# A change to a kernel

A Trainium2 kernel in Tile for eight cores. Each change is traced through the code before it is run; then its result is given, and at the end why.

## The inputs

From the reference program:

~~~python
D_MODEL = 1024
BATCH = 1
SEQ = 2048
DEPTH = 1
HG_HEADS = 8
HG_DK = 128
HG_DV = D_MODEL // HG_HEADS
HG_CHUNK = 64
RET_HEADS = 8
RET_DV = D_MODEL // RET_HEADS
RET_DK = RET_DV // 2
RET_CHUNK = 128
ROPE_BASE = 10000.0
EPS = 1e-6
HG_Q = HG_HEADS * HG_DK
HG_V = HG_HEADS * HG_DV
RET_Q = RET_HEADS * RET_DK
RET_V = RET_HEADS * RET_DV
SPLITS = [HG_Q, HG_Q, HG_V, HG_V, RET_Q, RET_Q, RET_V, RET_V, D_MODEL, D_MODEL]
D_IN = sum(SPLITS)
kernel_name = "hybrid_hgrn2_retention_gated_block"
_drawn_inputs = setup_float32
def setup_float32(seed: int = 0) -> dict:
    key = jax.random.key(0)
    ks = jax.random.split(key, 12)
    f32 = jnp.float32
    x = jax.random.normal(ks[0], (BATCH, SEQ, D_MODEL), f32)
    c = jax.random.normal(ks[1], (BATCH, D_MODEL), f32)
    norm_g = 1.0 + 0.05 * jax.random.normal(ks[2], (DEPTH, D_MODEL), f32)
    w_ada = 0.5 * D_MODEL ** -0.5 * jax.random.normal(ks[3], (DEPTH, D_MODEL, 3 * D_MODEL), f32)
    b_ada = 0.02 * jax.random.normal(ks[4], (DEPTH, 3 * D_MODEL), f32)
    w_in = D_MODEL ** -0.5 * jax.random.normal(ks[5], (DEPTH, D_MODEL, D_IN), f32)
    hg_lb_logits = 0.5 * jax.random.normal(ks[6], (DEPTH + 1, HG_Q), f32)
    hg_norm_g = 1.0 + 0.05 * jax.random.normal(ks[7], (DEPTH, HG_V), f32)
    ret_norm_g = 1.0 + 0.05 * jax.random.normal(ks[8], (DEPTH, RET_V), f32)
    w_out = D_MODEL ** -0.5 * jax.random.normal(ks[9], (DEPTH, D_MODEL, D_MODEL), f32)
    final_g = 1.0 + 0.05 * jax.random.normal(ks[10], (D_MODEL,), f32)
    return {"x": x, "c": c, "norm_g": norm_g, "w_ada": w_ada, "b_ada": b_ada,
            "w_in": w_in, "hg_lb_logits": hg_lb_logits, "hg_norm_g": hg_norm_g,
            "ret_norm_g": ret_norm_g, "w_out": w_out, "final_g": final_g}
def setup_float32(seed=0):
    import zlib
    import numpy as np
    out = dict(_drawn_inputs(seed))
    spreads = {}
    factors = {'norm_g': 4.096, 'b_ada': 3.833, 'hg_lb_logits': 8.0, 'hg_norm_g': 8.0, 'ret_norm_g': 8.0}
    for name, (base, spread) in spreads.items():
        noise = np.random.default_rng([zlib.crc32(name.encode()), seed]).standard_normal(out[name].shape)
        drawn = base * np.exp(spread * noise) if base else spread * noise
        out[name] = __import__('jax').numpy.asarray(drawn.astype(out[name].dtype))
    for name, factor in factors.items():
        out[name] = (out[name] * factor).astype(out[name].dtype)
    return out
def setup_inputs():
    return {k: jnp.asarray(v).astype(jnp.bfloat16) for k, v in setup_float32(0).items()}
~~~

## The kernel

This version passes the check below.

~~~python
import numpy as np
import ml_dtypes
import concourse.bass as bass
from concourse import mybir
BF = mybir.dt.bfloat16
F32 = mybir.dt.float32
U16 = mybir.dt.uint16
A = mybir.AluOpType
AF = mybir.ActivationFunctionType
D, L, P = 1024, 2048, 128
NB, CB = 4, 4
EPS = 1e-6
GROUP = [list(range(8))]
LEVELS = (1, 2, 4, 8, 16, 32, 64)
def input_shard_spec():
    return {"c": (None, ("core_a", "core_b", "hbm")), "w_ada": (None, ("core_a", "core_b", "hbm"), None)}
def _tables():
    pos = np.arange(L, dtype=np.float64)
    inv = 1.0 / (10000.0 ** np.linspace(0.0, 1.0, 32))
    ang = pos[:, None] * inv[None, :]
    cs = np.stack([np.cos(ang), np.sin(ang)])
    cs = cs.reshape(2, 16, P, 32).transpose(2, 0, 1, 3)
    rot = np.zeros((8, P, 2, 16, 2, 32))
    gam = np.zeros((8, P, 1), np.float32)
    i = np.arange(P, dtype=np.float64)
    for h in range(8):
        g = 1.0 - 2.0 ** (-5.0 - h)
        rot[h, :, :, :, 0, :] = cs * (g ** (i + 1))[:, None, None, None]
        rot[h, :, :, :, 1, :] = cs * (g ** -(i + 1) * 64.0 ** -0.5)[:, None, None, None]
        gam[h] = g ** 128
    s = np.arange(P)[:, None]
    masks = np.zeros((P, 7 * 64 + P + P), np.uint16)
    for li, c in enumerate(LEVELS):
        t = np.array([u for u in range(P) if (u // c) % 2 == 1])[None, :]
        masks[:, li * 64:(li + 1) * 64] = (s // (2 * c) == t // (2 * c)) & ((s // c) % 2 == 0)
    masks[:, 448:448 + P] = np.eye(P)
    masks[:, 448 + P:] = s <= np.arange(P)[None, :]
    return (rot.reshape(8, P, 2048).astype(ml_dtypes.bfloat16), gam, masks,
            np.eye(P).astype(ml_dtypes.bfloat16))
def kernel(tc, ins, outs):
    nc = tc.nc
    ET = mybir.EngineType
    with tc.manual_schedule(engines={ET.PE, ET.DVE, ET.Activation, ET.Pool, ET.SP}):
        _kernel(tc, nc, ins, outs[0])
def _kernel(tc, nc, ins, out):
    V, S, G, T = nc.vector, nc.scalar, nc.gpsimd, nc.tensor
    rot_np, gam_np, mask_np, eye_np = _tables()
    rot_d = nc.inline_tensor(rot_np, name="rot_tab")
    gam_d = nc.inline_tensor(gam_np, name="gam_tab")
    mask_d = nc.inline_tensor(mask_np, name="mask_tab")
    eye_d = nc.inline_tensor(eye_np, name="eye_tab")
    with tc.sbuf_pool(name="const", bufs=1) as cp, \
            tc.sbuf_pool(name="work", bufs=2) as wp, \
            tc.psum_pool(name="psum", bufs=2) as pp:
        def ptile(tag, shape=(P, 512), dt=F32, bufs=2):
            return pp.tile(list(shape), dt, tag=tag, name=tag, bufs=bufs)
        def const(name, shape, dt=BF):
            return cp.tile(list(shape), dt, name=name)
        eye = const("eye", [P, P])
        rows = const("rows", [34, P])
        xt = [const(f"xt{j}", [P, D]) for j in range(2)]
        wada = const("wada", [P, 3 * D])
        W = const("W", [P, 8, 1152])
        wout = const("wout", [P, 8, D])
        rot = const("rot", [P, 2, 16, 64])
        gam = const("gam", [P, 1], F32)
        masks = const("masks", [P, 704], U16)
        gnrm = const("gnrm", [P, 2, P])
        fing = const("fing", [P, D])
        mhalf = const("mhalf", [P, 16], F32)
        ones = const("ones", [P, P])
        warm = const("warm", [P, 512])
        mall = const("mall", [P, 8, 16], F32)
        gall = const("gall", [P, 8, 8], F32)
        hTp = [const(f"hTp{j}", [P, 2, 8, 8, 64]) for j in range(2)]
        hT = [hTp[b // 2][:, b % 2] for b in range(NB)]
        mrecv = [const(f"mrecv{j}", [P, 8, P]) for j in range(2)]
        orecv = [const(f"orecv{j}", [P, 8, D]) for j in range(2)]
        csl32 = const("csl32", [P, 3], F32)
        csl = const("csl", [P, 1])
        ccol = const("ccol", [P, 1])
        S.dma_start(out=ccol[:], in_=ins["c"].rearrange("o p -> p o"))
        S.dma_start(out=wada[:, 0:2048], in_=ins["w_ada"][0, :, 0:2048])
        pid = nc.sync.partition_id()
        SP = nc.sync
        def load_x(j, h):
            SP.dma_start(out=xt[j][64 * h:64 * h + 64, :],
                         in_=ins["x"][0, bass.ds(pid * 64 + 512 * (2 * j + h), 64), :])
        wi = ins["w_in"][0].rearrange("(k p) n -> p k n", p=P)
        def loadw(dst, src, n):
            SP.dma_start(out=W[:, :, dst:dst + n], in_=wi[:, :, bass.ds(pid * n + src, n)])
        def hold(ap):
            V.memset(ap, 0.0)
        load_x(0, 0)
        load_x(0, 1)
        SP.dma_start(out=eye[:], in_=eye_d[:, :])
        loadw(128, 1024, 128)
        SP.dma_start(out=rows[0:24, :], in_=ins["b_ada"].rearrange("o (k p) -> (o k) p", p=P))
        SP.dma_start(out=rows[24:32, :], in_=ins["norm_g"].rearrange("o (k p) -> (o k) p", p=P))
        SP.dma_start(out=rows[32:34, :], in_=ins["hg_lb_logits"][:, bass.ds(pid * 128, 128)])
        loadw(0, 0, 128)
        loadw(256, 2048, 128)
        V.memset(warm[:], 0.0)
        V.memset(mhalf[:], -0.5)
        V.memset(ones[:], 1.0)
        S.activation(csl32[:, 2:3], mhalf[:, 0:1], AF.Sigmoid)
        def dummy(n):
            pw = ptile("st", bufs=1)
            for _ in range(n):
                T.matmul(pw[:], ones[:], warm[:], start=True, stop=True)
        dummy(6)
        S.activation(csl32[:, 0:1], ccol[:], AF.Sigmoid)
        V.tensor_tensor(csl[:], ccol[:], csl32[:, 0:1], A.mult)
        mpart = const("mpart", [P, 24], F32)
        amod = const("amod", [P, 24], F32)
        gate = const("gate", [P, D])
        snd = [const(f"snd{b}", [P, 8, 64]) for b in range(NB)]
        xsq = const("xsq", [P, D])
        xn = [const(f"xn{j}", [P, D]) for j in range(2)]
        xr = const("xr", [P, 4], F32)
        pt = ptile("tr", (P, 1024), BF, 1)
        cc_box = tc.collective(replica_groups=GROUP, sems=14, stream="all",
                               shared_outs=[mall[:], gall[:]] + hT + [t[:] for t in mrecv] + [t[:] for t in orecv])
        cc = cc_box.__enter__()
        def bcast(i, dst, src, pat, kw="repeat"):
            inc = cc.remote_dma_broadcast_einops(dst, src, remote_sem=cc.sems[i], **{kw: pat})
            cc.wait_inc(cc.sems[i], inc, acquire=[dst])
        RP, HP, AP_ = "R p f -> S p R f", "R p k f -> S p k R f", "R p S f -> S p R f"
        pm = ptile("proj")
        for n in range(16):
            T.matmul(pm[:, n:n + 1], wada[:, 128 * n:128 * n + 128], csl[:], start=True, stop=True)
        V.tensor_copy(mpart[:, 0:16], pm[:, 0:16])
        dummy(5)
        bcast(0, mall[:], mpart[:, 0:16], RP)
        def xnorm(j):
            S.activation(xsq[:], xt[j][:], AF.Square, accum_out=xr[:, j:j + 1])
            V.tensor_scalar(xr[:, j:j + 1], xr[:, j:j + 1], 1.0 / D, EPS, A.mult, A.add)
            G.tensor_tensor(xr[:, 2 + j:3 + j], xr[:, j:j + 1], mhalf[:, 0:1], A.pow)
            V.tensor_scalar(xn[j][:], xt[j][:], xr[:, 2 + j:3 + j], None, A.mult)
        def xtrans(j):
            px = ptile("lev", (P, 1024), BF)
            for k in range(8):
                T.transpose(px[:, 128 * k:128 * k + 128], xn[j][:, 128 * k:128 * k + 128], eye[:])
            return px[:].rearrange("p (k h i) -> p k h i", k=8, h=2)
        xnorm(0)
        px0 = xtrans(0)
        V.tensor_copy(snd[0][:, 0:4], px0[:, 0:4, 0, :])
        bcast(1, hT[0][:, 0:4], snd[0][:, 0:4], HP)
        S.copy(snd[0][:, 4:8], px0[:, 4:8, 0, :])
        bcast(2, hT[0][:, 4:8], snd[0][:, 4:8], HP)
        S.copy(snd[1][:], px0[:, :, 1, :])
        hold(W[0:1, 0, 384:385])
        loadw(384, 4096, 64)
        loadw(448, 4608, 64)
        loadw(512, 5120, 128)
        SP.dma_start(out=masks[:], in_=mask_d[:, :])
        load_x(1, 0)
        load_x(1, 1)
        T.transpose(pt[:, 0:34], rows[:], eye[0:34, 0:34])
        cols = const("cols", [P, 34], F32)
        V.tensor_copy(cols[:], pt[:, 0:34])
        lb = const("lb", [P, 4], F32)
        V.tensor_tensor(lb[:, 0:1], cols[:, 32:33], cols[:, 33:34], A.subtract)
        S.activation(lb[:, 1:2], lb[:, 0:1], AF.Sigmoid)
        S.activation(lb[:, 2:3], lb[:, 0:1], AF.Sigmoid, scale=-1.0)
        V.tensor_scalar(lb[:, 3:4], lb[:, 2:3], -1.0, None, A.mult)
        V.tensor_reduce(amod[:, 0:16], mall[:].rearrange("p r f -> p f r"), mybir.AxisListType.X, A.add)
        V.tensor_tensor(amod[:, 0:16], amod[:, 0:16], cols[:, 0:16], A.add)
        V.scalar_tensor_tensor(amod[:, 8:16], amod[:, 8:16], 1.0, cols[:, 24:32], A.add, A.mult)
        dummy(8)
        Asb = [const(f"Asb{i}", [P, CB, P]) for i in range(2)]
        qkr = [const(f"qkr{i}", [P, CB, 192]) for i in range(2)]
        for i in range(2):
            V.memset(Asb[i][:], 0.0)
            V.memset(qkr[i][:], 0.0)
        ofin = [const(f"ofin{j}", [P, D]) for j in range(2)]
        st = [dict() for _ in range(NB)]
        def projT(b, col):
            ps = ptile("proj")
            o4 = ps[:].rearrange("p (r i c) -> p c r i", r=2, c=CB)
            for k in range(8):
                T.matmul(o4, W[:, k, col:col + 128],
                         hT[b][:, k].rearrange("p (c r) i -> p c r i", r=2), start=(k == 0), stop=(k == 7))
                if k == 3:
                    yield None
            yield ps
        def projN(b, c, lo, hi):
            ps = ptile("proj")
            for k in range(8):
                T.matmul(ps[:, 0:hi - lo], hT[b][:, k].rearrange("p r i -> p (r i)")[:, 128 * c:128 * c + 128],
                         W[:, k, lo:hi], start=(k == 0), stop=(k == 7))
                if k == 3:
                    yield None
            yield ps
        def gen_qf(b):
            d = st[b]
            for ps in projT(b, 128):
                if ps is None:
                    yield
            sg = wp.tile([P, 512], F32, name="sg", bufs=1)
            S.activation(sg[:], ps[:], AF.Sigmoid)
            d["f"] = f = wp.tile([P, P, CB], F32, name="f")
            G.tensor_scalar(f[:].rearrange("p t c -> p (t c)"), sg[:], lb[:, 2:3], lb[:, 1:2], A.mult, A.add)
            d["kk"] = kk = wp.tile([P, P, CB], BF, name="kk")
            V.tensor_scalar(kk[:].rearrange("p t c -> p (t c)"), sg[:], lb[:, 3:4], lb[:, 2:3], A.mult, A.add)
            d["Tf"] = Tf = [f[:]]
            n = P
            for _ in range(7):
                n //= 2
                tf = wp.tile([P, n, CB], F32, name=f"tf{n}", bufs=(2 if n == 1 else 1))
                pr = Tf[-1].rearrange("p (n two) c -> p n two c", two=2)
                G.tensor_tensor(tf[:], pr[:, :, 0, :], pr[:, :, 1, :], A.mult)
                Tf.append(tf[:])
            yield
            for ps in projT(b, 0):
                if ps is None:
                    yield
            sq = wp.tile([P, 512], BF, name="sq", bufs=1)
            S.activation(sq[:], ps[:], AF.Sigmoid)
            d["q"] = q = wp.tile([P, P, CB], BF, name="q")
            V.tensor_tensor(q[:].rearrange("p t c -> p (t c)"), ps[:], sq[:], A.mult)
            d["Tb"] = Tb = []
            n = P
            for i in range(7):
                tb = wp.tile([P, n, CB], BF, name=f"tb{n}")
                S.copy(tb[:], Tf[i])
                Tb.append(tb[:])
                n //= 2
            yield
        def gen_v(b):
            d = st[b]
            d["vv"] = vv = wp.tile([P, CB, 384], BF, name="vv")
            for c in range(CB):
                for ps in projN(b, c, 256, 640):
                    if ps is None:
                        yield
                S.copy(vv[:, c, :], ps[:, 0:384])
                yield
            qk = vv[:, :, 128:256].rearrange("p c (a h d) -> p c a h d", a=2, h=2)
            m1 = wp.tile([P, CB, 2, 2, 32], BF, name="m1", bufs=1)
            m2 = wp.tile([P, CB, 2, 2, 32], BF, name="m2", bufs=1)
            qkr_ = qkr[b % 2]
            for hh in range(2):
                cs = [rot[:, w, CB * b:CB * b + CB, :].rearrange("p c (a d) -> p c a d", a=2) for w in range(2)]
                G.tensor_tensor(m1[:, :, :, hh, :], qk[:, :, :, hh, :], cs[0], A.mult)
                G.tensor_tensor(m2[:, :, :, hh, :], qk[:, :, :, hh, :], cs[1], A.mult)
            rv_ = qkr_[:, :, 0:128].rearrange("p c (a h d) -> p c a h d", a=2, h=2)
            G.tensor_tensor(rv_[:, :, :, 0, :], m1[:, :, :, 0, :], m2[:, :, :, 1, :], A.subtract)
            G.tensor_tensor(rv_[:, :, :, 1, :], m1[:, :, :, 1, :], m2[:, :, :, 0, :], A.add)
        def gen_g(b):
            d = st[b]
            sz = wp.tile([P, CB, 512], BF, name="sz", bufs=1)
            zz = wp.tile([P, CB, 256], BF, name="zz", bufs=1)
            d["gg"] = gg = wp.tile([P, CB, 256], BF, name="gg")
            for c in range(CB):
                for ps in projN(b, c, 640, 1152):
                    if ps is None:
                        yield
                S.activation(sz[:, c, :], ps[:], AF.Sigmoid)
                V.tensor_tensor(zz[:, c, :], ps[:, 0:256], sz[:, c, 0:256], A.mult)
                if c % 2:
                    cc = slice(c - 1, c + 1)
                    G.tensor_tensor(sz[:, cc, 256:512], sz[:, cc, 256:512],
                                    gnrm[:].rearrange("p a e -> p (a e)").unsqueeze(1).to_broadcast([P, 2, 256]), A.mult)
                    V.tensor_tensor(gg[:, cc], zz[:, cc], sz[:, cc, 256:512], A.mult)
                yield
        def gen_att(b):
            d = st[b]
            q, kk, Tf, Tb, vv = d["q"], d["kk"], d["Tf"], d["Tb"], d["vv"]
            qf = q[:].rearrange("p t c -> p (t c)")
            Ab = Asb[b % 2]
            qkr_ = qkr[b % 2]
            qkT = wp.tile([P, CB, 2, P], BF, name="qkT", bufs=1)
            sc = wp.tile([P, CB, P], BF, name="sc", bufs=1)
            kt = wp.tile([P, CB, P], BF, name="kt", bufs=1)
            def ret_t():
                pq = ptile("tr", (P, 1024), BF, 1)
                for c in range(CB):
                    T.transpose(pq[:, 256 * c:256 * c + 128], qkr_[:, c, 0:128], eye[:])
                    T.transpose(pq[:, 256 * c + 128:256 * c + 256], qkr_[:, c, 64:192], eye[:])
                S.copy(qkT[:].rearrange("p c a t -> p (c a t)"), pq[:])
            def ret_s():
                pscr = ptile("lev")
                for c in range(CB):
                    T.matmul(pscr[:, 128 * c:128 * c + 128], qkT[:, c, 1, :], qkT[:, c, 0, :], start=True, stop=True)
                V.tensor_tensor(sc[:], pscr[:].rearrange("p (c t) -> p c t", c=CB),
                                masks[:, 576:704].unsqueeze(1).to_broadcast([P, CB, P]), A.mult)
            def ret_u():
                pst = ptile("st", bufs=1)
                for c in range(CB):
                    T.matmul(pst[:, 128 * c:128 * c + 128], qkr_[:, c, 64:192], vv[:, c, 256:384], start=True, stop=True)
                d["R"] = Rn = wp.tile([P, CB, P], F32, name="Rn")
                d["Rb"] = Rb = wp.tile([P, CB, P], BF, name="Rb")
                for c in range(CB):
                    prev = Rn[:, c - 1] if c else (st[b - 1]["R"][:, CB - 1] if b else None)
                    if prev is None:
                        V.tensor_copy(Rn[:, 0], pst[:, 0:128])
                    else:
                        V.scalar_tensor_tensor(Rn[:, c], prev, gam[:, 0:1], pst[:, 128 * c:128 * c + 128], A.mult, A.add)
                S.activation(Rb[:], Rn[:], AF.Copy, scale=gam[:, 0:1])
            def outs(a, lhs, vo, lhs2, key):
                po = ptile("o")
                for c in range(CB):
                    first = b == 0 and c == 0
                    T.matmul(po[:, 128 * c:128 * c + 128], lhs(c), vv[:, c, vo:vo + 128], start=True, stop=first)
                    if not first:
                        T.matmul(po[:, 128 * c:128 * c + 128], lhs2(c), d[key][:, c - 1] if c else st[b - 1][key][:, CB - 1],
                                 start=False, stop=True)
                for c in range(CB):
                    S.activation(junk[:], po[:, 128 * c:128 * c + 128], AF.Square, accum_out=ss[:, a, c:c + 1])
                V.tensor_scalar(ss[:, a], ss[:, a], 1.0 / P, EPS, A.mult, A.add)
                G.tensor_tensor(rs[:, a], ss[:, a], mhalf[:, 0:CB], A.pow)
                return po
            def gated(a, po):
                for c in range(CB):
                    V.scalar_tensor_tensor(m_[:, a, c, :], po[:, 128 * c:128 * c + 128], rs[:, a, c:c + 1],
                                           d["gg"][:, c, 128 * a:128 * a + 128], A.mult, A.mult)
            ss = wp.tile([P, 2, CB], F32, name="ss")
            rs = wp.tile([P, 2, CB], F32, name="rs")
            junk = wp.tile([P, P], BF, name="junk")
            m_ = wp.tile([P, 2, CB, P], BF, name="m_", bufs=1)
            pd = ptile("lev")
            for c in range(CB):
                T.matmul(pd[:, 128 * c:128 * c + 128], kk[:, :, c], q[:, :, c], start=True, stop=True)
            V.tensor_tensor(qf, qf, Tb[0].rearrange("p t c -> p (t c)"), A.mult)
            V.copy_predicated(Ab[:], masks[:, 448:576].unsqueeze(1).to_broadcast([P, CB, P]),
                              pd[:].rearrange("p (c t) -> p c t", c=CB))
            yield 1
            for li, c2 in enumerate(LEVELS):
                qv = q[:].rearrange("p (n two w) c -> p n two w c", two=2, w=c2)
                kv = kk[:].rearrange("p (n two w) c -> p n two w c", two=2, w=c2)
                nb = 64 // c2
                pl_ = ptile("lev")
                for c in range(CB):
                    T.matmul(pl_[:, 64 * c:64 * c + 64].rearrange("p (n w) -> p n w", w=c2),
                             kk[:, :, c], qv[:, :, 1, :, c], start=True, stop=True)
                tbv = Tb[li].rearrange("p (n two) c -> p n two c", two=2)
                for dst, src in ((qv[:, :, 1], tbv[:, :, 0, :]), (kv[:, :, 0], tbv[:, :, 1, :])):
                    V.tensor_tensor(dst, dst, src.unsqueeze(2).to_broadcast([P, nb, c2, CB]), A.mult)
                Av = Ab[:].rearrange("p c (n two w) -> p c n two w", two=2, w=c2)
                if c2 == 64 or c2 == 1:
                    ov = Av[:, :, 0, 1, :] if c2 == 64 else Av[:, :, :, 1, 0]
                    V.copy_predicated(ov, masks[:, 64 * li:64 * li + 64].unsqueeze(1).to_broadcast([P, CB, 64]),
                                      pl_[:, 0:256].rearrange("p (c t) -> p c t", c=CB))
                else:
                    V.copy_predicated(
                        Av[:, :, :, 1, :],
                        masks[:, 64 * li:64 * li + 64].rearrange("p (n w) -> p n w", w=c2).unsqueeze(1).to_broadcast([P, CB, nb, c2]),
                        pl_[:, 0:256].rearrange("p (c n w) -> p c n w", c=CB, w=c2))
                yield 1
                if li == 1:
                    ret_t()
                    yield 1
                if li == 2:
                    ret_s()
                    ret_u()
                    yield 1
                if li == 3:
                    poB = outs(1, lambda c: sc[:, c, :], 256, lambda c: qkT[:, c, 0, :], "Rb")
                    yield 1
            pk = ptile("tr", (P, 1024), BF, 1)
            for c in range(CB):
                T.transpose(pk[:, 128 * c:128 * c + 128], kk[:, :, c], eye[:])
            S.copy(kt[:].rearrange("p c d -> p (c d)"), pk[:, 0:512])
            yield 1.5
            pst = ptile("st", bufs=1)
            for c in range(CB):
                T.matmul(pst[:, 128 * c:128 * c + 128], kt[:, c, :], vv[:, c, 0:128], start=True, stop=True)
            d["S"] = Sn = wp.tile([P, CB, P], F32, name="Sn")
            d["Sb"] = Sb = wp.tile([P, CB, P], BF, name="Sb")
            for c in range(CB):
                prev = Sn[:, c - 1] if c else (st[b - 1]["S"][:, CB - 1] if b else None)
                if prev is None:
                    V.tensor_copy(Sn[:, 0], pst[:, 0:128])
                else:
                    V.scalar_tensor_tensor(Sn[:, c], prev, Tf[7][:, 0, c:c + 1], pst[:, 128 * c:128 * c + 128], A.mult, A.add)
            S.copy(Sb[:], Sn[:])
            gated(1, poB)
            yield 1.5
            poA = outs(0, lambda c: Ab[:, c, :], 0, lambda c: q[:, :, c], "Sb")
            yield 2
            gated(0, poA)
            V.tensor_tensor(m_[:, 0], m_[:, 0], m_[:, 1], A.add)
            yield 1.5
            pmt = ptile("tr", (P, 1024), BF, 1)
            mT = wp.tile([P, 512], BF, name="mT")
            for c in range(CB):
                T.transpose(pmt[:, 128 * c:128 * c + 128], m_[:, 0, c, :], eye[:])
            S.copy(mT[:], pmt[:, 0:512])
            mdst = mrecv[b // 2][:, :, 64 * (b % 2):64 * (b % 2) + 64]
            bcast(7 + b, mdst, mT[:].rearrange("p (s f) -> p s f", s=8), AP_, "rearrange")
            yield 0.5
        def gen_fin(blocks, sem, early=True):
            j = blocks[0] // 2
            lo, hi = 64 * (blocks[0] % 2), 64 * (blocks[-1] % 2) + 64
            of = ofin[j]
            orv = orecv[j][lo:hi]
            py = [None, None]
            yb = wp.tile([P, D], F32, name="yb", bufs=1)
            fs = wp.tile([P, 4], F32, name="fs")
            junk = wp.tile([P, 512], BF, name="fj", bufs=1)
            for hh in range(2):
                py[hh] = ptile("proj")
                T.matmul(py[hh][0:hi], eye[:, 0:hi], xt[j][:, 512 * hh:512 * hh + 512], start=True, stop=False)
                for k in range(8):
                    T.matmul(py[hh][0:hi], mrecv[j][:, k, 0:hi], wout[:, k, 512 * hh:512 * hh + 512], start=False, stop=(k == 7))
                    if k == 3:
                        yield
                S.activation(junk[lo:hi], py[hh][lo:hi], AF.Square, accum_out=fs[lo:hi, hh:hh + 1])
                if early:
                    S.copy(yb[lo:hi, 512 * hh:512 * hh + 512], py[hh][lo:hi])
                yield
            V.tensor_tensor(fs[lo:hi, 2:3], fs[lo:hi, 0:1], fs[lo:hi, 1:2], A.add)
            V.tensor_scalar(fs[lo:hi, 2:3], fs[lo:hi, 2:3], 1.0 / D, EPS, A.mult, A.add)
            G.tensor_tensor(fs[lo:hi, 3:4], fs[lo:hi, 2:3], mhalf[lo:hi, 0:1], A.pow)
            for hh in range(2):
                V.scalar_tensor_tensor(of[lo:hi, 512 * hh:512 * hh + 512], yb[lo:hi, 512 * hh:512 * hh + 512] if early else py[hh][lo:hi], fs[lo:hi, 3:4],
                                       fing[lo:hi, 512 * hh:512 * hh + 512], A.mult, A.mult)
            bcast(sem, orv, of[lo:hi], RP)
            for b in blocks:
                SP.dma_start(out=out[0, 512 * b:512 * b + 512, :].rearrange("(r i) d -> i r d", i=64),
                             in_=orecv[j][64 * (b % 2):64 * (b % 2) + 64, :, :])
        def run(*gens):
            for g in gens:
                for _ in g:
                    pass
        def chain(*gens):
            for g in gens:
                yield from g
        def merge(a, b, scale=1.0):
            acc = 0.0
            for w in a:
                acc += w * scale
                while acc >= 1.0:
                    next(b, None)
                    acc -= 1.0
            for _ in b:
                pass
        for k in range(8):
            if k % 3 == 2:
                S.activation(hT[0][:, k], hT[0][:, k], AF.Identity, bias=amod[:, k:k + 1], scale=amod[:, 8 + k:9 + k])
            else:
                V.tensor_scalar(hT[0][:, k], hT[0][:, k], amod[:, 8 + k:9 + k], amod[:, k:k + 1], A.mult, A.add)
        def affine(b):
            for k in range(8):
                V.tensor_scalar(snd[b][:, k, :], snd[b][:, k, :], amod[:, 8 + k:9 + k], amod[:, k:k + 1], A.mult, A.add)
            bcast(b + 2, hT[b], snd[b][:], HP)
        affine(1)
        run(gen_qf(0))
        hold(W[0:1, 0, 640:641])
        loadw(640, 3072, 128)
        loadw(768, 6144, 128)
        loadw(896, 7168, 128)
        loadw(1024, 8192, 128)
        SP.dma_start(out=rot[:].rearrange("p a b c -> p (a b c)"), in_=rot_d[bass.ds(pid, 1), :, :].rearrange("o p f -> (o p) f"))
        SP.dma_start(out=gam[:], in_=gam_d[bass.ds(pid, 1), :, :].rearrange("o p f -> (o p) f"))
        SP.dma_start(out=gnrm[:, 0, :], in_=ins["hg_norm_g"][:, bass.ds(pid * 128, 128)].to_broadcast([P, P]))
        SP.dma_start(out=gnrm[:, 1, :], in_=ins["ret_norm_g"][:, bass.ds(pid * 128, 128)].to_broadcast([P, P]))
        SP.dma_start(out=wada[:, 2048:3072], in_=ins["w_ada"][0, :, 2048:3072])
        run(gen_v(0))
        def gen_x1():
            xnorm(1)
            for _ in range(4):
                yield
            px1 = xtrans(1)
            S.copy(snd[2][:], px1[:, :, 0, :])
            S.copy(snd[3][:], px1[:, :, 1, :])
            yield
            affine(2)
            yield
            affine(3)
        def gen_gate():
            pmg = ptile("proj")
            for n in range(8):
                T.matmul(pmg[:, n:n + 1], wada[:, 2048 + 128 * n:2176 + 128 * n], csl[:], start=True, stop=True)
            V.tensor_copy(mpart[:, 16:24], pmg[:, 0:8])
            bcast(6, gall[:], mpart[:, 16:24], RP)
            SP.dma_start(out=wout[:], in_=ins["w_out"][0].rearrange("(k p) n -> p k n", p=P))
            SP.dma_start(out=fing[:], in_=ins["final_g"].rearrange("(o n) -> o n", o=1).to_broadcast([P, D]))
            for _ in range(6):
                yield
            V.tensor_reduce(amod[:, 16:24], gall[:].rearrange("p r f -> p f r"), mybir.AxisListType.X, A.add)
            V.tensor_tensor(amod[:, 16:24], amod[:, 16:24], cols[:, 16:24], A.add)
            dg = xsq[:].rearrange("p (k e) -> p k e", k=8)
            for k in range(8):
                V.tensor_scalar(dg[:, k], eye[:], amod[:, 16 + k:17 + k], None, A.mult)
            yield
            yield
            for h in range(2):
                pg = ptile("proj")
                for k in range(4):
                    T.matmul(pg[:, 128 * k:128 * k + 128], ones[:], dg[:, 4 * h + k], start=True, stop=True)
                S.copy(gate[:, 512 * h:512 * h + 512], pg[:])
                yield
        def gen_wout():
            for k in range(8):
                V.tensor_tensor(wout[:, k, :], wout[:, k, :], gate[:], A.mult)
                yield
                yield
        def both(a, b):
            for _ in a:
                next(b, None)
                yield
            for _ in b:
                yield
        merge(gen_att(0), both(chain(gen_qf(1), gen_g(0), gen_v(1)), chain(gen_x1(), gen_gate())))
        merge(gen_att(1), both(chain(gen_qf(2), gen_g(1), gen_v(2)), gen_wout()))
        merge(gen_att(2), chain(gen_qf(3), gen_g(2), gen_fin([0, 1], 11), gen_v(3)), 1.25)
        merge(gen_att(3), chain(gen_g(3), gen_fin([2], 12)), 0.65)
        run(gen_fin([3], 13, False))
        cc_box.__exit__(None, None, None)
~~~

## The check

Each version is built for the chip and then run in the instruction-level simulator with its race detector on. The run must end, and the outputs must be finite and agree with the reference within bounds. A version can fail by a data race, a semaphore race, a deadlock, NaN or inf, wrong values, a read of memory that it has not written, or a refusal by the build. The simulator fills memory that was never written with NaN and refuses most reads of bytes that still belong to an earlier tile. Tile gives a tile its slot at its first write; tiles of one tag take their slots in the order in which the code first writes them, while other ready work may be reordered; a deadlock over slots is found when the kernel is built.

## Change 1, to the kernel above

~~~diff
--- before.py
+++ after.py
@@ -132,6 +132,11 @@
         V.tensor_copy(mpart[:, 0:16], pm[:, 0:16])
         dummy(5)
         bcast(0, mall[:], mpart[:, 0:16], RP)
+        Asb = [const(f"Asb{i}", [P, CB, P]) for i in range(2)]
+        qkr = [const(f"qkr{i}", [P, CB, 192]) for i in range(2)]
+        for i in range(2):
+            G.memset(Asb[i][:], 0.0)
+            G.memset(qkr[i][:], 0.0)
         def xnorm(j):
             S.activation(xsq[:], xt[j][:], AF.Square, accum_out=xr[:, j:j + 1])
             V.tensor_scalar(xr[:, j:j + 1], xr[:, j:j + 1], 1.0 / D, EPS, A.mult, A.add)
@@ -168,12 +173,20 @@
         V.tensor_tensor(amod[:, 0:16], amod[:, 0:16], cols[:, 0:16], A.add)
         V.scalar_tensor_tensor(amod[:, 8:16], amod[:, 8:16], 1.0, cols[:, 24:32], A.add, A.mult)
         dummy(8)
-        Asb = [const(f"Asb{i}", [P, CB, P]) for i in range(2)]
-        qkr = [const(f"qkr{i}", [P, CB, 192]) for i in range(2)]
-        for i in range(2):
-            V.memset(Asb[i][:], 0.0)
-            V.memset(qkr[i][:], 0.0)
         ofin = [const(f"ofin{j}", [P, D]) for j in range(2)]
+        pending = []
+        def defer(n, fn):
+            pending.append([n, fn])
+        def tick():
+            for it in pending:
+                it[0] -= 1
+            ready = [it for it in pending if it[0] <= 0]
+            pending[:] = [it for it in pending if it[0] > 0]
+            for _, fn in ready:
+                fn()
+        def flush():
+            while pending:
+                tick()
         st = [dict() for _ in range(NB)]
         def projT(b, col):
             ps = ptile("proj")
@@ -182,7 +195,9 @@
                 T.matmul(o4, W[:, k, col:col + 128],
                          hT[b][:, k].rearrange("p (c r) i -> p c r i", r=2), start=(k == 0), stop=(k == 7))
                 if k == 3:
+                    tick()
                     yield None
+            tick()
             yield ps
         def projN(b, c, lo, hi):
             ps = ptile("proj")
@@ -190,7 +205,9 @@
                 T.matmul(ps[:, 0:hi - lo], hT[b][:, k].rearrange("p r i -> p (r i)")[:, 128 * c:128 * c + 128],
                          W[:, k, lo:hi], start=(k == 0), stop=(k == 7))
                 if k == 3:
+                    tick()
                     yield None
+            tick()
             yield ps
         def gen_qf(b):
             d = st[b]
@@ -200,10 +217,10 @@
             sg = wp.tile([P, 512], F32, name="sg", bufs=1)
             S.activation(sg[:], ps[:], AF.Sigmoid)
             d["f"] = f = wp.tile([P, P, CB], F32, name="f")
+            d["kk"] = kk = wp.tile([P, P, CB], BF, name="kk")
+            d["Tf"] = Tf = [f[:]]
+            d["Tb"] = Tb = []
             G.tensor_scalar(f[:].rearrange("p t c -> p (t c)"), sg[:], lb[:, 2:3], lb[:, 1:2], A.mult, A.add)
-            d["kk"] = kk = wp.tile([P, P, CB], BF, name="kk")
-            V.tensor_scalar(kk[:].rearrange("p t c -> p (t c)"), sg[:], lb[:, 3:4], lb[:, 2:3], A.mult, A.add)
-            d["Tf"] = Tf = [f[:]]
             n = P
             for _ in range(7):
                 n //= 2
@@ -211,6 +228,15 @@
                 pr = Tf[-1].rearrange("p (n two) c -> p n two c", two=2)
                 G.tensor_tensor(tf[:], pr[:, :, 0, :], pr[:, :, 1, :], A.mult)
                 Tf.append(tf[:])
+            defer(1, lambda: V.tensor_scalar(kk[:].rearrange("p t c -> p (t c)"), sg[:], lb[:, 3:4], lb[:, 2:3], A.mult, A.add))
+            def tbcopy(i):
+                def go():
+                    tb = wp.tile([P, P >> i, CB], BF, name=f"tb{P >> i}")
+                    S.copy(tb[:], Tf[i])
+                    Tb.append(tb[:])
+                return go
+            for i in range(7):
+                defer(2 + i, tbcopy(i))
             yield
             for ps in projT(b, 0):
                 if ps is None:
@@ -218,51 +244,53 @@
             sq = wp.tile([P, 512], BF, name="sq", bufs=1)
             S.activation(sq[:], ps[:], AF.Sigmoid)
             d["q"] = q = wp.tile([P, P, CB], BF, name="q")
-            V.tensor_tensor(q[:].rearrange("p t c -> p (t c)"), ps[:], sq[:], A.mult)
-            d["Tb"] = Tb = []
-            n = P
-            for i in range(7):
-                tb = wp.tile([P, n, CB], BF, name=f"tb{n}")
-                S.copy(tb[:], Tf[i])
-                Tb.append(tb[:])
-                n //= 2
+            defer(1, lambda: V.tensor_tensor(q[:].rearrange("p t c -> p (t c)"), ps[:], sq[:], A.mult))
             yield
         def gen_v(b):
             d = st[b]
             d["vv"] = vv = wp.tile([P, CB, 384], BF, name="vv")
+            m1 = wp.tile([P, CB, 2, 2, 32], BF, name="m1", bufs=1)
+            m2 = wp.tile([P, CB, 2, 2, 32], BF, name="m2", bufs=1)
+            qkr_ = qkr[b % 2]
+            qk = vv[:, :, 128:256].rearrange("p c (a h d) -> p c a h d", a=2, h=2)
+            rv_ = qkr_[:, :, 0:128].rearrange("p c (a h d) -> p c a h d", a=2, h=2)
+            def rotary(c0):
+                cc = slice(c0, c0 + 2)
+                for hh in range(2):
+                    cs = [rot[:, w, CB * b + c0:CB * b + c0 + 2, :].rearrange("p c (a d) -> p c a d", a=2) for w in range(2)]
+                    G.tensor_tensor(m1[:, cc, :, hh, :], qk[:, cc, :, hh, :], cs[0], A.mult)
+                    G.tensor_tensor(m2[:, cc, :, hh, :], qk[:, cc, :, hh, :], cs[1], A.mult)
+                G.tensor_tensor(rv_[:, cc, :, 0, :], m1[:, cc, :, 0, :], m2[:, cc, :, 1, :], A.subtract)
+                G.tensor_tensor(rv_[:, cc, :, 1, :], m1[:, cc, :, 1, :], m2[:, cc, :, 0, :], A.add)
             for c in range(CB):
                 for ps in projN(b, c, 256, 640):
                     if ps is None:
                         yield
                 S.copy(vv[:, c, :], ps[:, 0:384])
-                yield
-            qk = vv[:, :, 128:256].rearrange("p c (a h d) -> p c a h d", a=2, h=2)
-            m1 = wp.tile([P, CB, 2, 2, 32], BF, name="m1", bufs=1)
-            m2 = wp.tile([P, CB, 2, 2, 32], BF, name="m2", bufs=1)
-            qkr_ = qkr[b % 2]
-            for hh in range(2):
-                cs = [rot[:, w, CB * b:CB * b + CB, :].rearrange("p c (a d) -> p c a d", a=2) for w in range(2)]
-                G.tensor_tensor(m1[:, :, :, hh, :], qk[:, :, :, hh, :], cs[0], A.mult)
-                G.tensor_tensor(m2[:, :, :, hh, :], qk[:, :, :, hh, :], cs[1], A.mult)
-            rv_ = qkr_[:, :, 0:128].rearrange("p c (a h d) -> p c a h d", a=2, h=2)
-            G.tensor_tensor(rv_[:, :, :, 0, :], m1[:, :, :, 0, :], m2[:, :, :, 1, :], A.subtract)
-            G.tensor_tensor(rv_[:, :, :, 1, :], m1[:, :, :, 1, :], m2[:, :, :, 0, :], A.add)
+                if c % 2:
+                    rotary(c - 1)
+                yield
         def gen_g(b):
             d = st[b]
             sz = wp.tile([P, CB, 512], BF, name="sz", bufs=1)
             zz = wp.tile([P, CB, 256], BF, name="zz", bufs=1)
             d["gg"] = gg = wp.tile([P, CB, 256], BF, name="gg")
+            def mult_z(c, ps):
+                return lambda: V.tensor_tensor(zz[:, c, :], ps[:, 0:256], sz[:, c, 0:256], A.mult)
+            def mult_g(c):
+                cc = slice(c - 1, c + 1)
+                return lambda: V.tensor_tensor(gg[:, cc], zz[:, cc], sz[:, cc, 256:512], A.mult)
             for c in range(CB):
                 for ps in projN(b, c, 640, 1152):
                     if ps is None:
                         yield
                 S.activation(sz[:, c, :], ps[:], AF.Sigmoid)
-                V.tensor_tensor(zz[:, c, :], ps[:, 0:256], sz[:, c, 0:256], A.mult)
+                defer(1, mult_z(c, ps))
                 if c % 2:
                     cc = slice(c - 1, c + 1)
                     G.tensor_tensor(sz[:, cc, 256:512], sz[:, cc, 256:512],
                                     gnrm[:].rearrange("p a e -> p (a e)").unsqueeze(1).to_broadcast([P, 2, 256]), A.mult)
-                    V.tensor_tensor(gg[:, cc], zz[:, cc], sz[:, cc, 256:512], A.mult)
+                    defer(3, mult_g(c))
                 yield
         def gen_att(b):
             d = st[b]
@@ -308,7 +336,7 @@
                                  start=False, stop=True)
                 for c in range(CB):
                     S.activation(junk[:], po[:, 128 * c:128 * c + 128], AF.Square, accum_out=ss[:, a, c:c + 1])
-                V.tensor_scalar(ss[:, a], ss[:, a], 1.0 / P, EPS, A.mult, A.add)
+                G.tensor_scalar(ss[:, a], ss[:, a], 1.0 / P, EPS, A.mult, A.add)
                 G.tensor_tensor(rs[:, a], ss[:, a], mhalf[:, 0:CB], A.pow)
                 return po
             def gated(a, po):
@@ -348,21 +376,21 @@
                         masks[:, 64 * li:64 * li + 64].rearrange("p (n w) -> p n w", w=c2).unsqueeze(1).to_broadcast([P, CB, nb, c2]),
                         pl_[:, 0:256].rearrange("p (c n w) -> p c n w", c=CB, w=c2))
                 yield 1
-                if li == 1:
+                if li == 2:
                     ret_t()
                     yield 1
-                if li == 2:
+                if li == 3:
                     ret_s()
                     ret_u()
                     yield 1
-                if li == 3:
+                if li == 6:
                     poB = outs(1, lambda c: sc[:, c, :], 256, lambda c: qkT[:, c, 0, :], "Rb")
                     yield 1
             pk = ptile("tr", (P, 1024), BF, 1)
             for c in range(CB):
                 T.transpose(pk[:, 128 * c:128 * c + 128], kk[:, :, c], eye[:])
             S.copy(kt[:].rearrange("p c d -> p (c d)"), pk[:, 0:512])
-            yield 1.5
+            yield 2
             pst = ptile("st", bufs=1)
             for c in range(CB):
                 T.matmul(pst[:, 128 * c:128 * c + 128], kt[:, c, :], vv[:, c, 0:128], start=True, stop=True)
@@ -375,10 +403,11 @@
                 else:
                     V.scalar_tensor_tensor(Sn[:, c], prev, Tf[7][:, 0, c:c + 1], pst[:, 128 * c:128 * c + 128], A.mult, A.add)
             S.copy(Sb[:], Sn[:])
+            yield 2
+            poA = outs(0, lambda c: Ab[:, c, :], 0, lambda c: q[:, :, c], "Sb")
+            yield 1
             gated(1, poB)
-            yield 1.5
-            poA = outs(0, lambda c: Ab[:, c, :], 0, lambda c: q[:, :, c], "Sb")
-            yield 2
+            yield 1
             gated(0, poA)
             V.tensor_tensor(m_[:, 0], m_[:, 0], m_[:, 1], A.add)
             yield 1.5
@@ -405,7 +434,9 @@
                 for k in range(8):
                     T.matmul(py[hh][0:hi], mrecv[j][:, k, 0:hi], wout[:, k, 512 * hh:512 * hh + 512], start=False, stop=(k == 7))
                     if k == 3:
+                        tick()
                         yield
+                tick()
                 S.activation(junk[lo:hi], py[hh][lo:hi], AF.Square, accum_out=fs[lo:hi, hh:hh + 1])
                 if early:
                     S.copy(yb[lo:hi, 512 * hh:512 * hh + 512], py[hh][lo:hi])
@@ -424,6 +455,7 @@
             for g in gens:
                 for _ in g:
                     pass
+            flush()
         def chain(*gens):
             for g in gens:
                 yield from g
@@ -431,11 +463,15 @@
             acc = 0.0
             for w in a:
                 acc += w * scale
+                if acc < 1.0:
+                    tick()
                 while acc >= 1.0:
-                    next(b, None)
+                    if next(b, tick) is tick:
+                        tick()
                     acc -= 1.0
             for _ in b:
                 pass
+            flush()
         for k in range(8):
             if k % 3 == 2:
                 S.activation(hT[0][:, k], hT[0][:, k], AF.Identity, bias=amod[:, k:k + 1], scale=amod[:, 8 + k:9 + k])
@@ -446,18 +482,17 @@
                 V.tensor_scalar(snd[b][:, k, :], snd[b][:, k, :], amod[:, 8 + k:9 + k], amod[:, k:k + 1], A.mult, A.add)
             bcast(b + 2, hT[b], snd[b][:], HP)
         affine(1)
-        run(gen_qf(0))
         hold(W[0:1, 0, 640:641])
+        SP.dma_start(out=rot[:].rearrange("p a b c -> p (a b c)"), in_=rot_d[bass.ds(pid, 1), :, :].rearrange("o p f -> (o p) f"))
+        SP.dma_start(out=gam[:], in_=gam_d[bass.ds(pid, 1), :, :].rearrange("o p f -> (o p) f"))
         loadw(640, 3072, 128)
         loadw(768, 6144, 128)
         loadw(896, 7168, 128)
         loadw(1024, 8192, 128)
-        SP.dma_start(out=rot[:].rearrange("p a b c -> p (a b c)"), in_=rot_d[bass.ds(pid, 1), :, :].rearrange("o p f -> (o p) f"))
-        SP.dma_start(out=gam[:], in_=gam_d[bass.ds(pid, 1), :, :].rearrange("o p f -> (o p) f"))
         SP.dma_start(out=gnrm[:, 0, :], in_=ins["hg_norm_g"][:, bass.ds(pid * 128, 128)].to_broadcast([P, P]))
         SP.dma_start(out=gnrm[:, 1, :], in_=ins["ret_norm_g"][:, bass.ds(pid * 128, 128)].to_broadcast([P, P]))
         SP.dma_start(out=wada[:, 2048:3072], in_=ins["w_ada"][0, :, 2048:3072])
-        run(gen_v(0))
+        run(chain(gen_qf(0), gen_v(0)))
         def gen_x1():
             xnorm(1)
             for _ in range(4):
@@ -506,6 +541,6 @@
         merge(gen_att(0), both(chain(gen_qf(1), gen_g(0), gen_v(1)), chain(gen_x1(), gen_gate())))
         merge(gen_att(1), both(chain(gen_qf(2), gen_g(1), gen_v(2)), gen_wout()))
         merge(gen_att(2), chain(gen_qf(3), gen_g(2), gen_fin([0, 1], 11), gen_v(3)), 1.25)
-        merge(gen_att(3), chain(gen_g(3), gen_fin([2], 12)), 0.65)
+        merge(gen_att(3), chain(gen_g(3), gen_fin([2], 12)), 0.8)
         run(gen_fin([3], 13, False))
         cc_box.__exit__(None, None, None)
~~~

### Trace

1. The diff, in order.
   - `Asb`/`qkr` allocation and zeroing move up behind `bcast(0, ...)`, from V to G. Same consts, same shapes.
   - `defer`/`tick`/`flush` are new: a Python list of counters that emits an instruction later in program order.
   - `projT`/`projN` call `tick()` after k=3 and after k=7.
   - `gen_qf`: the `kk` write, the seven `tb` copies and the `q` product are deferred (`sg`, `tf*`, `tb*`, and a `proj` bank).
   - `gen_v`: `rotary` runs per pair of chunks (`m1`, `m2`, `qkr`).
   - `gen_g`: `mult_z` (reads `proj`) is deferred by 1, `mult_g` by 3.
   - `gen_att`: `ss` scaling goes to G; `ret_t`, `ret_s`/`ret_u`, `poB` and `gated(1, poB)` move later; yields change.
   - `gen_fin`, `run`, `merge`: ticks and flushes.
   - Tail: `gen_qf(0)` is chained with `gen_v(0)`, the hold and the rot/gam loads move up; 0.65 becomes 0.8.

2. Zeroing. `G.memset(Asb[i][:], 0.0)` and `qkr` are in SBUF, which GpSimd may write. The first consumers are `V.copy_predicated(Ab[:], ...)` and `rotary`, both traced far later, so Tile orders G to V for the first and G to G for the second. Columns 128:192 of `qkr` still get their zeros, under the same names. Closed.

3. Do the closures capture the right values? `mult_z(c, ps)` and `tbcopy(i)` bind by argument. The `kk` lambda uses `kk`, `sg` and `lb`, none rebound. The `q` lambda uses `ps`, last assigned by the second `projT`, and `sq`. `P >> i` for i=0..6 gives 128, 64, ..., 2, the old sizes; each `tb` matches `Tf[i]`. Delays 2..8 keep the `Tb` appends in order 0..6.

4. Do the deferred writes precede their readers? Block 0: `run(chain(gen_qf(0), gen_v(0)))` ends in `flush()`, so `kk`, `q` and all of `Tb` are emitted before `gen_att(0)`. Later blocks: `qf(b+1)` lies inside the merge with `gen_att(b)`, and `merge` ends in `flush()` before `gen_att(b+1)`. `Tb` is a shared list object, complete by then.

5. `gg` is tighter: `gen_g(b)` runs beside `gen_att(b)`, and `gated(1, poB)` reads it. Weights yielded before `gated(1, poB)`: pd 1, seven levels 7, ret_t 1, ret_s/ret_u 1, poB 1, pk 2, state 2, poA 1, total 16.
   - Merge of 0 (and of 1): 16 steps of `both`. `qf` takes steps 1-4, `g` steps 5-12. At step 12 `z3` (1) and the second `mult_g` (3) are deferred; ticks at 13, 14, 15 emit them. Step 15 is before 16.
   - Merge of 2: 16 × 1.25 = 20 steps; `g` ends at 12 and `gen_fin`'s ticks at 13, 14, 15 emit it.
   - Merge of 3: 16 × 0.8 = 12.8, so about 12 steps; `g(3)` is steps 1-8, `fin` ticks at 9, 10, 11, plus the extra ticks where `acc < 1.0`. Emitted in time.
   `mult_g` always follows both `mult_z` it reads: 3 ticks against 1. The old fraction 0.65 would have given 10 steps, but the extra ticks and 0.8 cover it.

6. Can a deferred read of a `proj` bank form a cycle? There are two slots. A new tile's first matmul waits for the deferred V read of the slot's former tile. A cycle needs a V instruction emitted before that read which waits for PE work queued behind the new matmul.
   - Plain chain: chunk c in slot X with `mult_z` pending, chunk c+1 in slot Y, and the tick after its k=3 emits `mult_z(c)`; c+2 takes X afterwards. No wait on an unemitted read.
   - `qf`: the kk projection in X is read by S at once; `q` in Y is deferred; the next projection takes X and its tick emits the `q` product.

7. `gen_gate` inserts `proj` tiles with no tick, so its placement is counted. `gen_x1` yields at b-steps 1-4, transposes at 5, `affine(2)` at 6, and at 7 runs `affine(3)` and falls into `gen_gate`, which writes `pmg`. a-step 7 is the first half of g chunk 1 (slot X), whose tick has just emitted `mult_z(0)`; `pmg` takes slot Y, so its release is already on V's queue.
   - Step 8 finishes chunk 1 and defers `z1`. Step 9 opens chunk 2 while chunk 1 still holds slot X for `z1`, not yet emitted; it takes slot Y, which waits only for `V.tensor_copy(mpart[:, 16:24], ...)`, emitted at step 7. Between chunk 2's k=0 and the tick after k=3 no V instruction is emitted; the level instructions of `gen_att` from before step 9 depend only on PE work ahead of chunk 2. V reaches that copy, Y is released, PE goes on. No cycle.
   - `pg` for h=0, 1: six yields cover 7-12, dg is at 13, an empty step at 14, then 15 and 16. a-steps 15 and 16 are `gen_v(1)` chunk 1. At 16 `pg` takes the slot of the `pg` for h=0, whose only reader, the `S.copy` into `gate`, is immediate.

8. `gen_fin` after `g(2)`: `z3` in X, `py[0]` in Y, its k=3 tick emits `z3`, `py[1]` takes X afterwards; after `g(3)` the extra tick where `acc < 1.0` emits `z3` ahead of `py[0]`. For `gen_fin([3], ..., False)`, the preceding flush leaves nothing pending.

9. Single-buffered tags: `sg`, `sq`, `zz`, `sz`, `tf64`..`tf2`. The next block's writers come one merge later; every deferred reader has been flushed before them. `tf1` keeps two slots for `Tf[7]`, read in `gen_att(b)` while `qf(b+1)` writes the other.

10. `rotary` at c0=0 and 2: `m1`/`m2` halves are written and read per pair, `vv` chunks c0, c0+1 just copied by S; `rot` slices `CB*b+c0 : +2` reach 14:16 for b=3. `qkr[b%2]` was last read in block b-2. Between consecutive Pool instructions each core reads its own partitions, which the Trainium skill's GPSIMD page treats as core-local, and Tile tracks the RAW besides.

11. `gen_att` order: `ret_t` precedes `ret_s` and `ret_u`, these precede `poB`; `qkT`, `sc`, `R`, `Rb` are all written first. `poB` and `poA` fit `o`'s two slots, and both are released before block b+1's. `tr` and `st` with one slot each are read by S or V immediately. PSUM tags still total proj 2, lev 2, st 1, tr 1, o 2 = 8 banks. `G.tensor_scalar(ss...)` has SBUF operands only.

12. Loads: the hold on `W[0:1, 0, 640:641]` stays before `loadw(640, ...)`; `rot`, `gam` are read only later. Collective semaphore indices are unchanged. `next(b, tick) is tick` only on exhaustion, since the generators yield None.

13. Forecast: nothing fails. The riskiest new access is the late `mult_z` read of a `proj` bank around `pmg`, closed by the k=3 `tick()` emitting `mult_z(0)` ahead of `pmg`; next is `gg` before `gated(1, poB)`, closed by the 16-step count. A pass is expected.

Verdict before the run: it passes the check (chance of passing: 86 in 100).

### Result

The version passed the check.

## Why change 1 passed

A near version read memory that it had not written, or went out of bounds:

~~~text
concourse.bass_interp.WorkerFailure: Worker process crashed during simulation: 6 (exit code 1)
Worker 6 raised RuntimeError: Attempt to read data for sbuf tensor gg_491 (id: 95) accessed memory that's uninitialized
~~~

From that version to this one:

~~~diff
--- before.py
+++ after.py
@@ -404,8 +404,9 @@
                     V.scalar_tensor_tensor(Sn[:, c], prev, Tf[7][:, 0, c:c + 1], pst[:, 128 * c:128 * c + 128], A.mult, A.add)
             S.copy(Sb[:], Sn[:])
-            gated(1, poB)
             yield 2
             poA = outs(0, lambda c: Ab[:, c, :], 0, lambda c: q[:, :, c], "Sb")
-            yield 2
+            yield 1
+            gated(1, poB)
+            yield 1
             gated(0, poA)
             V.tensor_tensor(m_[:, 0], m_[:, 0], m_[:, 1], A.add)
~~~

The rule is in the code: a tile must be written, in emitted order, before it is read. `gg` is where it could have broken. `defer(3, mult_g(c))` no longer writes it on the spot but three ticks later.

In the first two merges `gen_qf` takes steps 1 to 4 of the other stream and `gen_g` 5 to 12. Chunk 3 registers its last `mult_g` at step 12, after that step's own tick. The `projN` ticks of `gen_v` at 13, 14 and 15 count it down, so `gg[:, 2:4]` is written at step 15.

`gated(1, poB)` now stands after weights 1 + 7 + 1 + 1 + 1 + 2 + 2 + 1 = 16, so 16 steps are emitted first.

The near version calls it straight after `S.copy(Sb[:], Sn[:])`, before `yield 2` and the yield that follows `poA` (`yield 2` there, `yield 1` here). That leaves 13 steps, with two ticks missing, so `gg[:, c, 128:256]` for chunks 2 and 3 is read unwritten. The message names `gg_491` as uninitialized. The reader is `gated(1, poB)`: the only other reader of `gg`, `gated(0, poA)`, stands in the near version after 13 + 2 + 2 = 17 steps of these merges, past step 15.

Before the change the read came after 12.5, so 12 steps, and `gg` was complete at step 12 because both products were emitted at once.

On a chip. No chip run of this version is shown, and a pass in the simulator leaves that open.

The trace in hindsight. The forecast was right. Step 5 decided it: its total of 16 and the ticks at 13, 14 and 15 recount correctly, and the near version's failure at 13 confirms that this margin is real. For the last two merges its counts also hold: 16 × 1.25 = 20, and 16 × 0.8 = 12.8, so 12 steps. Step 13 ranks the `mult_z` read around `pmg` above `gg`; the near version's message concerns `gg`. The pass settles that the late `proj` reads of steps 6 to 8 close no slot cycle.

To carry over. Where a producer is postponed by a counter that another generator's steps tick down, add up the consumer's yield weights at each merge scale and compare them with the step at which the last postponed write is emitted.
